# A change to a kernel

A Trainium2 kernel in raw Bass. Each change is traced through the code before it is run; then its result is given, and at the end why.

## The inputs

From the reference program:

~~~python
D_MODEL = 1024
BATCH = 1
SEQ = 256
DEPTH = 2
N_MIXERS = 3
BLOCK = 128
RMS_EPS = 1e-6
SWA_HEADS = 16
SWA_KV_HEADS = 2
SWA_HEAD_DIM = 64
SWA_WINDOW = 128
REL_BUCKETS = 32
REL_MAX_DIST = 128
SB_HEADS = 16
SB_HEAD_DIM = 64
MLA_HEADS = 16
MLA_NOPE_DIM = 64
MLA_ROPE_DIM = 32
MLA_V_DIM = 64
MLA_Q_RANK = 384
MLA_KV_RANK = 256
ROPE_THETA = 10000.0
FFN_DIM = 2816
N_EXPERTS = 8
TOP_K = 2
EXPERT_DIM = 3584
kernel_name = 'hybrid_swa_stickbreak_mla_moe_trunk'
_drawn_inputs = setup_inputs
def setup_inputs(seed: int = 0) -> dict:
    key = jax.random.key(seed)
    ks = jax.random.split(key, 24)
    f32 = jnp.float32
    nA, nB, nC = _n_layers_of(0), _n_layers_of(1), _n_layers_of(2)
    n_dense, n_moe = len(range(0, DEPTH, 2)), len(range(1, DEPTH, 2))
    def w(k, shape, fan_in):
        return jax.random.normal(k, shape, f32) * (fan_in ** -0.5)
    def gain(k, shape):
        return 1.0 + 0.02 * jax.random.normal(k, shape, f32)
    qkv_a = (SWA_HEADS + 2 * SWA_KV_HEADS) * SWA_HEAD_DIM
    mla_down = MLA_Q_RANK + MLA_KV_RANK + MLA_ROPE_DIM
    return {
        'x': jax.random.normal(ks[0], (BATCH, SEQ, D_MODEL), f32),
        'rel_bias': 0.5 * jax.random.normal(ks[1], (REL_BUCKETS, SWA_HEADS), f32),
        'attn_norm': gain(ks[2], (DEPTH, D_MODEL)),
        'ffn_norm': gain(ks[3], (DEPTH, D_MODEL)),
        'final_norm': gain(ks[4], (D_MODEL,)),
        'swa_w_qkv': w(ks[5], (nA, D_MODEL, qkv_a), D_MODEL),
        'swa_b_qkv': 0.02 * jax.random.normal(ks[6], (nA, qkv_a), f32),
        'swa_sinks': 0.5 * jax.random.normal(ks[7], (nA, SWA_HEADS), f32),
        'swa_w_o': w(ks[8], (nA, SWA_HEADS * SWA_HEAD_DIM, D_MODEL), SWA_HEADS * SWA_HEAD_DIM),
        'sb_w_qkv': w(ks[9], (nB, D_MODEL, 3 * SB_HEADS * SB_HEAD_DIM), D_MODEL),
        'sb_w_o': w(ks[10], (nB, SB_HEADS * SB_HEAD_DIM, D_MODEL), SB_HEADS * SB_HEAD_DIM),
        'mla_w_down': w(ks[11], (nC, D_MODEL, mla_down), D_MODEL),
        'mla_q_norm': gain(ks[12], (nC, MLA_Q_RANK)),
        'mla_w_uq': w(ks[13], (nC, MLA_Q_RANK, MLA_HEADS * (MLA_NOPE_DIM + MLA_ROPE_DIM)), MLA_Q_RANK),
        'mla_kv_norm': gain(ks[14], (nC, MLA_KV_RANK)),
        'mla_w_ukv': w(ks[15], (nC, MLA_KV_RANK, MLA_HEADS * (MLA_NOPE_DIM + MLA_V_DIM)), MLA_KV_RANK),
        'mla_w_o': w(ks[16], (nC, MLA_HEADS * MLA_V_DIM, D_MODEL), MLA_HEADS * MLA_V_DIM),
        'ffn_w_gate': w(ks[17], (n_dense, D_MODEL, FFN_DIM), D_MODEL),
        'ffn_w_up': w(ks[18], (n_dense, D_MODEL, FFN_DIM), D_MODEL),
        'ffn_w_down': w(ks[19], (n_dense, FFN_DIM, D_MODEL), FFN_DIM),
        'moe_router': w(ks[20], (n_moe, D_MODEL, N_EXPERTS), D_MODEL),
        'moe_w_gate': w(ks[21], (n_moe, N_EXPERTS, D_MODEL, EXPERT_DIM), D_MODEL),
        'moe_w_up': w(ks[22], (n_moe, N_EXPERTS, D_MODEL, EXPERT_DIM), D_MODEL),
        'moe_w_down': w(ks[23], (n_moe, N_EXPERTS, EXPERT_DIM, D_MODEL), EXPERT_DIM),
    }
def setup_inputs(seed=0):
    import zlib
    import numpy as np
    out = dict(_drawn_inputs(seed))
    spreads = {}
    factors = {'final_norm': 2.872, 'swa_sinks': 5.349}
    for name, (base, spread) in spreads.items():
        noise = np.random.default_rng([zlib.crc32(name.encode()), seed]).standard_normal(out[name].shape)
        drawn = base * np.exp(spread * noise) if base else spread * noise
        out[name] = __import__('jax').numpy.asarray(drawn.astype(out[name].dtype))
    for name, factor in factors.items():
        out[name] = (out[name] * factor).astype(out[name].dtype)
    return out
~~~

## The kernel

This version passes the check below. Parts that the changes do not touch are left out, as marked.

~~~python
from contextlib import ExitStack
import numpy as np
import concourse.bass as bass
from concourse import mybir
F32 = mybir.dt.float32
F32R = mybir.dt.float32r
I32 = mybir.dt.int32
U32 = mybir.dt.uint32
ALU = mybir.AluOpType
ACT = mybir.ActivationFunctionType
AX = mybir.AxisListType
P = 128
SEQ, D = 256, 1024
TB = SEQ // P
DT = D // P
HALF = 512
DH = D // HALF
# ... lines 18 to 21 left out
GROUP = 4
# ... lines 23 to 27 left out
QUAD = 32
GROUPS = P // QUAD
CHUNKS = 3
CAP = CHUNKS * QUAD
# ... lines 32 to 34 left out
SPAN_TILES = SPAN // P
OUT = D // GROUPS
SLOTS = 8
SLOT = EDIM
# ... lines 39 to 52 left out
HALF_T = DT // 2
# ... lines 54 to 63 left out
        kind, b = name[1:]
        return kind != "down" and b < FFN_BLOCKS - 1 and (kind, b) != ("gate", 0)
    return name in (("q1", 1), ("k1", 0), ("k1", 1))
def unit_ends():
    ends, at = [], {}
    def add(name, *keys):
# ... lines 70 to 74 left out
    for kind, b in block_order(FFN_BLOCKS):
# ... lines 76 to 113 left out
    for tb in range(TB):
# ... lines 115 to 132 left out
        self.at, self.fills, self.frees, self.next = {}, [0] * 8, [0] * 8, 0
    def use(self, key, bank=None, counted=True):
        if bank is None:
            bank = self.next
            self.next = (bank + 1) % 8
        self.at[key] = (bank, self.fills[bank], self.frees[bank])
        self.fills[bank] += 1
        self.frees[bank] += counted
LAST = H // GROUP - 1
def plan():
# ... lines 143 to 171 left out
    for tb, bank in enumerate((4, 5)):
        u.use(("wo0", 0, tb), bank)
    u.use(("oT0", 1), 6)
    for tb, bank in enumerate((2, 7)):
# ... lines 176 to 186 left out
        for kind in ("gate", "up"):
# ... lines 188 to 194 left out
    for tb in range(TB):
# ... lines 196 to 211 left out
        for tb in range(TB):
# ... lines 213 to 215 left out
    for dh in range(DH):
        for tb in range(TB):
            u.use(("wo1", dh, tb), (4, 5, 0, 1)[2 * dh + tb])
    transposed("xT", (2, 3, 6, 7))
    u.use("quad logits", 4)
    u.use("logits", 5)
    u.use("places", 0)
    u.use(("first gather", 0), 1)
    u.use(("first gather", 1), 5)
    u.use("first slots", 7)
    fills, frees = list(u.fills), list(u.frees)
    for kind in ("g", "u"):
        for b in range(2 * CHUNKS):
            u.use((kind, b), b)
        if kind == "g":
# ... lines 231 to 243 stand in the diff
    def __init__(self, engine, sem):
        self.engine, self.sem, self.n, self.i, self.each = engine, sem, 0, None, 0
    def mark(self, instruction):
        instruction.then_inc(self.sem, 1)
        self.n += 1
    def settle(self):
        self.engine.wait_ge(self.sem, self.n if self.i is None else self.i * self.each + self.n)
# ... lines 251 to 256 left out
def build(nc, a):
    ctx = ExitStack()
    with ctx:
        def sb(name, shape, dt=F32):
            return ctx.enter_context(nc.sbuf_tensor(name, shape, dt))
        def sem(name):
            return ctx.enter_context(nc.semaphore(name))
        unit_size = HALF_T * HALF
        raw_area = sb("raw_area", [P, RAW * unit_size])
        x = sb("x", [P, TB, D])
        h = sb("h", [P, TB, D])
        qT = sb("qT", [P, FT, SEQ])
        kv_area = sb("kv_area", [P, 4096])
# ... lines 270 to 277 left out
        gain_row = sb("gain_row", [P, D])
# ... lines 279 to 287 left out
        sumsq = sb("sumsq", [P, TB, DH])
# ... lines 289 to 300 left out
        picks = sb("picks", [P, 12, TB])
        crowd = sb("crowd", [P, 8])
        posm = sb("posm", [P, TB, E])
        comb = sb("comb", [P, TB, E])
        pcol = sb("pcol", [P, TB, 1])
        top = sb("top", [P, TB, E])
# ... lines 307 to 317 stand in the diff
        with nc.sbuf_tensor("split_area", [P, split_size + input_size + 6 * HALF], F32R) as split_area:
            pass
        late_area = sb("late_area", [P, split_size + input_size + 6 * HALF])
        def place_of(area, n):
            return area[:, n * unit_size:(n + 1) * unit_size].rearrange("p (t n) -> p t n", t=HALF_T)
# ... lines 323 to 325 left out
        inT = split_area[:, split_size:split_size + input_size].rearrange("p (a t s) -> p a t s", a=2, t=DT)
# ... lines 327 to 329 left out
        slots = [area[:, n * SLOT:(n + 1) * SLOT] for area in (raw_area, late_area) for n in range(SLOTS // 2)]
        first_rows = gain_row[0:2 * DT, HALF + SEQ:HALF + SEQ + P]
        minus_ones = early_area[:, 0:P]
        other_rows = early_area[0:OTHERS, P:2 * P]
        router = early_area[:, :].rearrange("p (t e) -> p t e", t=DT)
        ident = ident_tile[:, :]
        tri = consts[:, C_TRI:C_TRI + P]
        before = consts[:, C_BEFORE:C_BEFORE + P]
# ... lines 338 to 341 left out
        bias_mask = kv_area[:, :].rearrange("p (h k) -> p h k", h=H)
# ... lines 343 to 345 left out
        gains = [c for n in range(2) for c in (first_columns[:, n * DT:(n + 1) * DT],
                                               columns[:, QKV_TILES + n * DT:QKV_TILES + (n + 1) * DT])]
# ... lines 348 to 357 left out
        kT = kv_area[:, 0:2048].rearrange("p (t s) -> p t s", t=FT)
        v_sb = kv_area[:, 2048:4096].rearrange("p (t s) -> p t s", t=TB)
# ... lines 360 to 372 left out
        act_up = work[:, 0:CHUNKS * SPAN].rearrange("p (c f) -> p c f", c=CHUNKS)
        w0 = CHUNKS * SPAN
        place = work[:, w0:w0 + TB * CAP].rearrange("p (t s) -> p t s", t=TB)
        w0 += TB * CAP
        x_gained = [work[:, w0 + n * HALF:w0 + (n + 1) * HALF] for n in range(TB)]
        w0 = (SLOTS // 2) * SLOT
        gathered = late_area[:, w0:w0 + DT * CAP].rearrange("p (t s) -> p t s", t=DT)
# ... lines 380 to 400 stand in the diff
        high_done = sem("high_done")
        low_done = sem("low_done")
        units_used = sem("units_used")
        minus_sinks_ready = sem("minus_sinks_ready")
        first_biases_ready = sem("first_biases_ready")
# ... lines 406 to 436 left out
        h_ready = sem("h_ready")
# ... lines 438 to 457 left out
        h_stored = sem("h_stored")
        weights_ready = sem("weights_ready")
        rows_gathered = sem("rows_gathered")
        slots_ready = sem("slots_ready")
        pool_steps = sem("pool_steps")
# ... lines 463 to 468 left out
        def begin(pe, key, i=None):
            b, _, n = USES[key]
            if looped(key):
                pe.wait_ge(psum_free[b], i * FREES[b] + n)
            elif n > 0:
                pe.wait_ge(psum_free[b], n)
            return bank[:, b, :]
        def filled(ins, key):
            ins.then_inc(psum_full[USES[key][0]], 1)
        def full(eng, key, i=None):
            b, n, _ = USES[key]
            eng.wait_ge(psum_full[b], i * FILLS[b] + (n + 1) if looped(key) else n + 1)
            return bank[:, b, :]
        def freed(ins, key):
            ins.then_inc(psum_free[USES[key][0]], 1)
        def taken(eng, key, i=None):
            b, _, n = USES[key]
            eng.wait_ge(psum_free[b], i * FREES[b] + (n + 1) if looped(key) else n + 1)
# ... lines 487 to 498 left out
        for kind in ("gate", "up"):
            for n in range(2):
                narrow[AT[("ffn", kind, FFN_BLOCKS - 1)] + n] = FFN - (FFN_BLOCKS - 1) * HALF
        def make_high(act, n):
# ... lines 503 to 507 left out
            nc.scalar.copy(high[n % SPLIT][:, :, 0:c], raw[r][:, :, 0:c]).then_inc(high_done, 1)
        def make_high_halves(act, n):
            r, c = n % RAW, narrow.get(n, HALF)
            act.wait_ge(raw_full[r], 16)
            for part, signal in ((0, half_high), (1, high_done)):
                tiles = slice(part * HALF_T // 2, (part + 1) * HALF_T // 2)
                nc.scalar.copy(high[n % SPLIT][:, tiles, 0:c], raw[r][:, tiles, 0:c]).then_inc(signal, 1)
        def make_low_halves(dve, n, halves):
            r, c = n % RAW, narrow.get(n, HALF)
            for part, made, signal in ((0, half_high, half_low), (1, high_done, low_done)):
                dve.wait_ge(made, halves if part == 0 else n + 1)
# ... lines 519 to 551 left out
        def _(sp):
            for tb in range(TB):
                sp.dma_start(x[:, tb, :], a["x"][0, tb * P:(tb + 1) * P, :]).then_inc(x_loaded[tb], 16)
            def load(n, dst, src):
                if n >= RAW:
                    sp.wait_ge(low_done, n - RAW + 1)
                sp.dma_start(dst, src).then_inc(raw_full[n % RAW], 16)
            def row_half(n, w, k, c0, c1):
                r0 = k * HALF_T * P
# ... lines 561 to 570 left out
            def quarters(n, w, c0):
                for k in range(2):
                    for dh in range(DH):
                        m, r0, lo = n + DH * k + dh, k * HALF_T * P, c0 + dh * HALF
                        load(m, raw[m % RAW][:, :, :],
                             w[r0:r0 + HALF_T * P, lo:lo + HALF].rearrange("(t p) n -> p t n", p=P))
            def rows(n, w, r0, r1):
# ... lines 578 to 583 left out
            sp.dma_start(consts[:, P:C_COLS], a["consts"][:, P:C_COLS]).then_inc(consts_loaded, 16)
            deep_half(AT["q0"] + 2, w, HALF)
            sp.wait_ge(rows_stored, 16)
            sp.dma_start(hankel,
                         bass.AP(bias_dram, 1, [[1, P], [2 * WINDOW, H], [1, WINDOW]])).then_inc(hankel_loaded, 16)
            deep_half(AT["q0"] + 3, w, HALF + SEQ)
            quarters(AT["wo0"], a["swa_w_o"][0], 0)
            for kind, b in block_order(FFN_BLOCKS):
# ... lines 592 to 594 left out
                else:
                    (rows if kind == "down" else columns)(AT[("ffn", kind, b)], a["ffn_w_" + kind][0], lo, hi)
# ... lines 597 to 599 left out
            quarters(AT["v1"], a["sb_w_qkv"][0], 2 * D)
            quarters(AT["wo1"], a["sb_w_o"][0], 0)
            def slot_clear(m):
                if m < SLOTS // 2:
                    last = -(-(m + 1) * SLOT // unit_size)
                    sp.wait_ge(low_done, N_MOE - RAW + last)
                else:
                    full(sp, ("wo1", 0 if m == SLOTS // 2 else DH - 1, TB - 1))
            def expert_loads(e, i):
                for m in range(LOADS):
                    if m >= SLOTS:
                        load_used(sp, m - SLOTS, 0 if i is None else i)
                    elif i is None:
                        slot_clear(m)
                    else:
                        load_used(sp, m - SLOTS + LOADS, i - 1)
# ... lines 616 to 623 stand in the diff
                    w = a["moe_w_down"][0][bass.ds(e, 1), r0:r0 + SPAN, :].rearrange("o f d -> (o f) d")
                    middle = SPAN_TILES // 2 * P
                    half = w[middle:middle + P, part * HALF:(part + 1) * HALF]
                    tiles = w[0:middle, :] if part == 0 else w[middle + P:SPAN, :]
                    if part == 1:
                        sp.dma_start(slot[:, 0:HALF], half).then_inc(arrived, 16)
                    c0 = part * HALF
                    sp.dma_start(slot[:, c0:c0 + middle * D // P].rearrange("p (t n) -> p t n", n=D),
                                 tiles.rearrange("(t p) n -> p t n", p=P)).then_inc(arrived, 16)
                    if part == 0:
                        sp.dma_start(slot[:, SLOT - HALF:SLOT], half).then_inc(arrived, 16)
            expert_loads(0, None)
            with sp.Fori(1, E) as i:
                expert_loads(i, i)
            sp.wait_ge(items_ready, 1)
            items = sp.value_load(n_items[0:1, 0:1], min_val=E, max_val=PASSES * E)
            with sp.If(items > E):
                with sp.Fori(E, items, E) as before_pass:
                    with sp.Fori(0, E) as e:
                        expert_loads(e, before_pass + e)
            sp.wait_ge(summed, (items - 1) * SUMS + SUM_STARTS)
            for tb in range(TB):
                sp.dma_start(x[:, tb, :], sum_rows(tb * P, (tb + 1) * P)).then_inc(x_back, 16)
            for tb in range(TB):
                for dh in range(DH):
                    if dh == 0:
                        sp.wait_ge(h_ready, TB * DH * (len(NORMS) - 1 - LATE) + tb + 1)
                    else:
                        sp.wait_ge(half_scaled, tb + 1)
                    cols = slice(dh * HALF, (dh + 1) * HALF)
                    sp.dma_start(a["out"][0, tb * P:(tb + 1) * P, cols], h[:, tb, cols]).then_inc(stored, 16)
            sp.wait_ge(stored, 16 * TB * DH)
        @block.gpsimd
        def _(pool):
# ... lines 658 to 663 left out
            taken(pool, "bias rows")
# ... lines 665 to 672 left out
            for n in range(2):
                heads = slice(n * H // 2, (n + 1) * H // 2)
# ... lines 675 to 680 left out
            taken(pool, "columns")
# ... lines 682 to 686 left out
            nc.gpsimd.tensor_tensor(router[:, :, 0:E], router[:, :, 0:E],
                                    gains[3].unsqueeze(2).to_broadcast([P, DT, E]), ALU.mult).then_inc(router_ready, 1)
            for n in range(FT):
                pool.wait_ge(fail_ready, n + 1)
                if n >= 2:
                    for half in range(2):
                        full(pool, ("z", n - 2, half))
# ... lines 694 to 711 stand in the diff
                pool.wait_ge(summed, i * SUMS + SUM_STARTS)
                for c in range(CHUNKS):
                    if c != 1:
                        taken(pool, ("y", c // 2), i)
                    pool.sem_inc(pool_steps, 1)
                    pool.indirect_dma_start(out=sum_dram[:, :],
                                            out_offset=bass.IndirectOffsetOnAxis(slot_row[c][:, 0:1], 0),
                                            in_=y_sb[:, c, :], in_offset=None, compute_op=ALU.add).then_inc(summed, 16)
            rows_for_next(items - 1)
            pool.wait_ge(gain_loaded, 16 * (len(NORMS) - LATE))
            pool.wait_ge(x_added, DH)
            nc.gpsimd.tensor_tensor(x_gained[0], x[:, 0, HALF:D], gain_row[:, HALF:D], ALU.mult).then_inc(half_gained[0], 1)
        @block.scalar
        def _(act):
            def load_gain(k):
                name, layer = NORMS[k]
                row = a[name].rearrange("(o d) -> o d", o=1) if layer is None else a[name][layer:layer + 1]
                if k > LATE:
                    act.wait_ge(h_ready, TB * DH * (k - LATE))
                act.dma_start(gain_row[:, :], row.to_broadcast([P, D])).then_inc(gain_loaded, 16)
# ... lines 732 to 734 left out
            steps = Steps(act, act_steps)
            def added(name):
                return lambda tb, dh: taken(act, (name, dh, tb))
# ... lines 738 to 783 left out
            def input_part_high(name, j):
                b = full(act, (name, j))
                nc.scalar.copy(inT_high[:, 2 * j:2 * j + 2, :].rearrange("p t s -> p (t s)"), b).then_inc(input_high_ready, 1)
# ... lines 787 to 858 left out
            def ffn_high(b):
# ... lines 860 to 868 left out
                nc.scalar.copy(hidden(b)[0], f_prod[:, 0:cols]).then_inc(f_high_ready, 1)
# ... lines 870 to 929 left out
            def routed_part(j):
                b = full(act, ("xT", j))
                freed(nc.scalar.copy(routed[:, 2 * j:2 * j + 2, :].rearrange("p t s -> p (t s)"), b), ("xT", j))
            norm(3, added("wo1"), lambda: (routed_part(1), routed_part(3)))
            nc.scalar.preload_act_table(ACT.Exp)
            load_gain(4)
# ... lines 936 to 955 stand in the diff
                item(i)
            k = len(NORMS) - 1
            nc.scalar.preload_act_table(ACT.Sqrt)
            for n in range(TB * DH):
                act.wait_ge(x_added, n + 1)
                squares(n // DH, n % DH)
            act.wait_ge(total_sq_ready, TB * (k + 1))
            nc.scalar.activation(root[:, :], total_sq[:, :], ACT.Sqrt, scale=1.0 / D, bias=eps[:, :]).then_inc(root_ready, TB)
            act.wait_ge(rstd_ready, 1)
            for tb in range(TB):
                act.wait_ge(half_gained[tb], 1)
                nc.scalar.mul(h[:, tb, HALF:D], x_gained[tb], rstd[:, k, tb:tb + 1]).then_inc(half_scaled, 1)
        @block.vector
        def _(dve):
            V = nc.vector
            steps = Steps(dve, dve_steps)
# ... lines 972 to 976 left out
            def add_to_x(key, tb, dh, i=None, scale=None):
                b = full(dve, key, i)
                part = x[:, tb, dh * HALF:(dh + 1) * HALF]
                if scale is None:
                    ins = V.tensor_tensor(part, part, b, ALU.add)
                else:
                    ins = V.scalar_tensor_tensor(part, b, scale, part, ALU.mult, ALU.add)
                freed(ins, key)
# ... lines 985 to 988 left out
            def norm(k, name=None, unit=None):
                def sum_of_halves(tb, sums):
                    dve.wait_ge(sumsq_ready, sums)
                    V.tensor_tensor(total_sq[:, tb:tb + 1], sumsq[:, tb, 0:1], sumsq[:, tb, 1:2],
                                    ALU.add).then_inc(total_sq_ready, 1)
# ... lines 994 to 999 left out
                def scaled(tb, halves=range(DH)):
                    for dh in halves:
                        cols = slice(dh * HALF, (dh + 1) * HALF)
                        V.scalar_tensor_tensor(h[:, tb, cols], x[:, tb, cols], rstd[:, k, tb:tb + 1], gain_row[:, cols],
                                               ALU.mult, ALU.mult).then_inc(h_ready, 1)
# ... lines 1005 to 1028 left out
            def input_part_low(name, j):
                inputs[0] += 1
                dve.wait_ge(input_high_ready, inputs[0])
                part = slice(2 * j, 2 * j + 2)
# ... lines 1033 to 1043 left out
            def row_scales(k, unit=None):
                dve.wait_ge(sumsq_ready, TB * DH * (k + 1))
                V.tensor_tensor(total_sq[:, :], sumsq[:, :, 0], sumsq[:, :, 1], ALU.add).then_inc(total_sq_ready, TB)
# ... lines 1047 to 1051 left out
                V.tensor_tensor(diagonal, ident.unsqueeze(1).to_broadcast([P, TB, P]),
                                rstd[:, k, :].unsqueeze(2).to_broadcast([P, TB, P]), ALU.mult).then_inc(diagonal_ready, 1)
# ... lines 1054 to 1059 left out
            def late_norm(k, name, unit, early, scales=(None, None)):
                def add(dh, tb):
# ... lines 1062 to 1104 left out
            V.tensor_scalar(minus_sinks[:, :].rearrange("p (g f j) -> p g f j", g=H // GROUP, f=2),
                            sinks[:, :].rearrange("p (g j f) -> p g f j", g=H // GROUP, f=2),
                            -1.0, None, ALU.mult).then_inc(minus_sinks_ready, 1)
            spread_scales(0)
            b = full(dve, "columns")
            V.tensor_scalar(first_biases[:, :], b[:, 0:2], SCALE, None, ALU.mult).then_inc(first_biases_ready, 1)
# ... lines 1111 to 1121 left out
            def biased(g):
# ... lines 1123 to 1125 left out
                for kind, c0, c1 in (("s1", 0, 2 * P), ("s0", 2 * P, 3 * P)):
                    for half in range(2):
                        first = GROUP * g + half
# ... lines 1129 to 1156 left out
            V.tensor_tensor(qT[:, 0:2, :], b.rearrange("p (t s) -> p t s", t=2), by_token(spread),
                            ALU.mult).then_inc(first_queries_ready, 1)
# ... lines 1159 to 1199 left out
            for kind, b in block_order(FFN_BLOCKS):
                if whole_depth(("ffn", kind, b)):
                    for c in range(2):
                        cols = slice(c * HALF, (c + 1) * HALF)
                        n = AT[("ffn", kind, b)] + c
                        if kind == "gate":
                            halves_added(("fg", b, c), n, f_gate[:, cols])
                            gate = f_gate[:, cols].rearrange("p (t s) -> p t s", t=2)
                            V.tensor_tensor(gate, gate, by_token(spread), ALU.mult).then_inc(gate_scaled, 1)
                        else:
# ... lines 1210 to 1213 left out
                            V.tensor_tensor(f_prod[:, cols], f_silu[:, cols], f_up[:, cols], ALU.mult).then_inc(prod_ready, 1)
# ... lines 1215 to 1236 left out
                elif kind == "down" and b < FFN_BLOCKS - 2:
                    ffn_low(b + 1)
                    if b == 1:
                        V.tensor_scalar(mask_scale[:, :], ident, -MASKED, None, ALU.mult).then_inc(masks_ready, 1)
# ... lines 1241 to 1244 left out
            for j in range(FT // 2):
                if j >= 2:
                    sums = head_sums[j % 2]
                    halves_added(("q1", j), AT["q1"] + j, sums)
                    V.scalar_tensor_tensor(qT[:, 2 * j:2 * j + 2, :], sums.rearrange("p (t s) -> p t s", t=2), SCALE,
                                           by_token(spread), ALU.mult, ALU.mult).then_inc(heads_ready, 1)
# ... lines 1251 to 1257 left out
            def keys_scaled(j):
                V.tensor_tensor(kT[:, 2 * j:2 * j + 2, :], head_sums[j % 2].rearrange("p (t s) -> p t s", t=2),
                                by_token(spread), ALU.mult).then_inc(heads_ready, 1)
# ... lines 1261 to 1311 left out
            def link(ins):
                steps.mark(ins)
                steps.settle()
# ... lines 1315 to 1326 left out
            freed(V.tensor_tensor(logits, b[:, 0:TB * E].rearrange("p (t e) -> p t e", t=TB), wide(rstd[:, 3, :]), ALU.mult),
                  "logits")
            taken(dve, "logits")
            for tb in range(TB):
                ins = V.max(top[:, tb, :], logits[:, tb, :])
            link(ins)
            for tb in range(TB):
                ins = V.max_index(top_at[:, tb, :], top[:, tb, :], logits[:, tb, :])
            link(ins)
            link(V.tensor_copy(R[2], top_at[:, :, :]))
# ... lines 1337 to 1340 left out
            link(ins)
            V.tensor_tensor(R[6], R[1], R[4], ALU.add).then_inc(picks_ready, 1)
            last_scaled[1]()
            b = full(dve, "places")
            link(V.scalar_tensor_tensor(posm[:, :, :], b[:, 0:TB * E].rearrange("p (t e) -> p t e", t=TB), 1.0, R[6],
                                        ALU.add, ALU.mult))
            for tb in range(TB):
                ins = V.tensor_scalar(place[:, tb, :], iota[:, 1:CAP + 1], posm[:, tb, 0:1], None, ALU.is_equal)
            ins.then_inc(place_ready, 1)
            last_scaled[2]()
            def choose(e):
                steps.mark(V.tensor_copy(pcol[:, :, :], posm[:, :, e]))
                steps.settle()
                for tb in range(TB):
                    ins = V.tensor_scalar(place[:, tb, :], iota[:, 1:CAP + 1], pcol[:, tb, :], None, ALU.is_equal)
# ... lines 1356 to 1370 stand in the diff
                link(V.tensor_tensor(slot_spare[:, :], slot_spare[:, :], slot_rows, ALU.add))
                for c in range(CHUNKS):
                    V.tensor_copy(slot_row[c][:, :], slot_spare[:, c:c + 1]).then_inc(slots_ready, 1)
                here = posm[:, :, bass.ds(i & (E - 1), 1)]
                steps.mark(V.tensor_scalar(here, here, -float(CAP), None, ALU.add))
# ... lines 1376 to 1383 stand in the diff
                    weight = slot_sum[:, b // 2, 1:2]
                    freed(V.scalar_tensor_tensor(swiglu_part(b), p[:, 0:PART], weight, swiglu_part(b), ALU.mult, ALU.mult),
                          ("u", b))
# ... lines 1387 to 1393 stand in the diff
                for c in range(CHUNKS):
                    ins = V.tensor_scalar(place_back[:, c, :], iota, slot_token[:, c:c + 1], None, ALU.is_equal)
                ins.then_inc(place_back_ready, 1)
                dve.wait_ge(x_back, 16 * TB)
                for tb in range(TB):
                    dve.wait_ge(scattered, tb + 1)
                    for dh in range(DH):
                        first = tb * GROUPS + 2 * dh
                        part = x[:, tb, dh * HALF:(dh + 1) * HALF].rearrange("p (q n) -> p q n", q=2)
                        V.tensor_tensor(part, part, bank[:, first:first + 2, 0:OUT], ALU.add).then_inc(x_added, 1)
            ins = V.tensor_reduce(crowd[:, 0:1], b[:, TB * E:(TB + 1) * E], axis=AX.X, op=ALU.max)
            freed(ins, "places")
            taken(dve, "places")
            for n in range(1, PASSES):
                V.tensor_scalar(crowd[:, n:n + 1], crowd[:, 0:1], float(n * CAP), float(E), ALU.is_gt, ALU.mult)
            link(V.memset(crowd[:, PASSES:PASSES + 1], float(E)))
            link(V.tensor_reduce(crowd[:, PASSES + 1:PASSES + 2], crowd[:, 1:PASSES + 1], axis=AX.X, op=ALU.add))
            V.tensor_copy(n_items[:, :], crowd[:, PASSES + 1:PASSES + 2]).then_inc(items_ready, 1)
            dve.wait_ge(gap_exp, 1)
            link(V.tensor_scalar(K[6], K[5], 1.0, None, ALU.add))
            link(V.reciprocal(K[7], K[6]))
            link(V.tensor_tensor(K[8], K[5], K[7], ALU.mult))
            link(V.tensor_tensor(R[7], R[1], wide(K[7]), ALU.mult))
# ... lines 1417 to 1427 stand in the diff
                steps.loop(i, 7)
                item(i)
                steps.end()
            steps.after(items - 1)
            last_rows_added()
            k = len(NORMS) - 1
            dve.wait_ge(gain_loaded, 16 * (k - LATE + 1))
            dve.wait_ge(x_added, TB * DH)
            V.tensor_tensor(x_gained[1], x[:, 1, HALF:D], gain_row[:, HALF:D], ALU.mult).then_inc(half_gained[1], 1)
            dve.wait_ge(sumsq_ready, len(NORM_ORDER) * (k + 1))
            V.tensor_tensor(total_sq[:, :], sumsq[:, :, 0], sumsq[:, :, 1], ALU.add).then_inc(total_sq_ready, TB)
# ... lines 1439 to 1441 left out
            for tb in range(TB):
                V.scalar_tensor_tensor(h[:, tb, 0:HALF], x[:, tb, 0:HALF], rstd[:, k, tb:tb + 1], gain_row[:, 0:HALF],
                                       ALU.mult, ALU.mult).then_inc(h_ready, 1)
        @block.tensor
        def _(pe):
            def mm(out, lhsT, rhs, start, stop, **kw):
                return nc.tensor.matmul(out, lhsT, rhs, start=start, stop=stop, **kw)
# ... lines 1449 to 1454 left out
            def product(out, left, right, start, stop, **kw):
                mm(out, left[0], right[0], start, False, **kw)
# ... lines 1457 to 1593 left out
            def keys_and_values_flipped():
# ... lines 1595 to 1597 left out
                for tb in range(TB):
                    ins = mm(b[:, tb * P:(tb + 1) * P], kv_rows[:, tb, 0:KV * HD], flip, tb == 0, tb == TB - 1,
                             skip_group_check=True)
# ... lines 1601 to 1700 left out
            def ffn_down(b):
                n0 = AT[("ffn", "down", b)]
                pe.wait_ge(f_low_ready, b + 1)
                for k in range(end(("ffn", "down", b)) - n0 + 1):
# ... lines 1705 to 1707 left out
                    steps = [(tb, s, dh) for tb in range(TB) for s in range(2) for dh in range(DH)]
                    if b == FFN_BLOCKS - 1:
                        steps = [(tb, s, dh) for dh in range(DH) for tb in range(TB) for s in range(2)]
                    for tb, s, dh in steps:
                        key = ("fy", dh, tb)
                        first = b == 0 and k == 0 and s == 0
# ... lines 1714 to 1738 left out
            def sb_scores(n):
# ... lines 1740 to 1748 left out
                for half in range(2):
                    diagonal = z[half].rearrange("p (k s) -> p k s", k=TB)[:, :, 0:P]
                    ins = mm(diagonal, mask_scale[:, :], mask_tri[:, :].unsqueeze(1).to_broadcast([P, TB, P]), False, False,
                             skip_group_check=True)
# ... lines 1753 to 1825 left out
            for dh in range(DH):
                for tb in range(TB):
                    taken(pe, ("wo1", dh, tb))
                    for t in range(dh * HALF_T, (dh + 1) * HALF_T):
                        key = ("xT", t // 2)
                        b = begin(pe, key) if tb == 0 and t % 2 == 0 else bank[:, USES[key][0], :]
                        c = t % 2 * SEQ + tb * P
                        ins = nc.tensor.transpose(b[:, c:c + P], x[:, tb, t * P:(t + 1) * P], ident)
                        if tb == TB - 1 and t % 2 == 1:
                            filled(ins, key)
            pe.wait_ge(router_ready, 1)
            b = begin(pe, "quad logits")
            for t in range(DT):
                if t % 2 == 0:
                    taken(pe, ("xT", t // 2))
                j = t % 4
                ins = mm(b[j * QUAD:(j + 1) * QUAD, 0:SEQ], router[:, t, :], routed[:, t, :], t < 4, t >= 4,
                         skip_group_check=True)
            filled(ins, "quad logits")
            b = begin(pe, "logits")
            taken(pe, "quad logits")
            for tb in range(TB):
                ins = mm(b[:, tb * E:(tb + 1) * E], quad_logits[:, tokens(tb)], fold, tb == 0, tb == TB - 1,
                         skip_group_check=True)
            filled(ins, "logits")
            keep_clock("places", 1)
            pe.wait_ge(picks_ready, 1)
            chosen = route[:, 6, :, :].rearrange("p t e -> p (t e)")
            b = begin(pe, "places")
# ... lines 1855 to 1880 stand in the diff
                    for c in range(CHUNKS):
                        ins = mm(b[quad(c), 0:3], place[:, tb, quad(c)], token[:, tb, :], tb == 0, tb == TB - 1,
                                 skip_group_check=True)
                filled(ins, key)
            def load(m, i):
                pe.wait_ge(load_full[m % SLOTS], i * LANDED[-1] + LANDED[m // SLOTS])
                return slots[m % SLOTS]
# ... lines 1888 to 1890 left out
            def gate_or_up(kind, m0, i):
                def part(b, t, w):
                    key = (kind, b)
                    out = begin(pe, key, i) if t == 0 else bank[:, USES[key][0], :]
                    w = w.rearrange("p (b j f) -> p j b f", j=GROUPS, f=QUAD)
                    for j in range(GROUPS):
                        ins = mm(out[quad(j), 0:PART].rearrange("p (b f) -> p b f", f=QUAD), gathered[:, t, quad(b // 2)],
                                 w[:, j, b % 2 * BLOCKS // 2:(b % 2 + 1) * BLOCKS // 2, :], t == 0, t == DT - 1,
                                 skip_group_check=True)
                    if t == DT - 1:
                        filled(ins, key)
                    return ins
                joint = DT if kind == "g" else DT - 2
                for t in range(joint):
                    w = load(m0 + t, i)
                    for b in range(2 * CHUNKS):
                        ins = part(b, t, w)
                    load_done(ins, m0 + t)
                last = [(t, load(m0 + t, i)) for t in range(joint, DT)]
                for b in range(2 * CHUNKS):
                    for t, w in last:
                        ins = part(b, t, w)
                        if b == 2 * CHUNKS - 1:
                            load_done(ins, m0 + t)
            def expert_down(i):
                for j in range(GROUPS):
                    m = 2 * DT + 2 * j
                    w = [load(m, i), None]
                    for s in range(SPAN_TILES):
                        if s == SPAN_TILES // 2:
                            w[1] = load(m + 1, i)
                        for c in range(CHUNKS):
                            n = j * SPAN_TILES + s
                            if n % (BLOCKS // 2) == 0:
                                pe.wait_ge(hidden_ready, i * (2 * CHUNKS) + (2 * c + n // (BLOCKS // 2) + 1))
                            first, final = (j, s) == (0, 0), (j, s) == (GROUPS - 1, SPAN_TILES - 1)
                            key = ("y", c // 2)
                            out = begin(pe, key, i) if first and c != 1 else bank[:, USES[key][0], :]
                            cols = slice(c % 2 * OUT, (c % 2 + 1) * OUT)
                            for q in range(GROUPS):
                                part, c0 = divmod(s * D + q * OUT, SLOT)
                                ins = mm(out[quad(q), cols], hidden_turned[:, c, n * QUAD:(n + 1) * QUAD], w[part][:, c0:c0 + OUT],
                                         first and c != 1, final, skip_group_check=True)
                            if final and c > 0:
                                filled(ins, key)
# ... lines 1936 to 1945 stand in the diff
                slot_sums("next", i)
                gate_or_up("u", DT, i)
                expert_down(i)
            def last_scattered(i):
# ... lines 1950 to 1957 stand in the diff
                            ins = mm(bank[:, tb * GROUPS + q, 0:OUT], place_back[quad(q), c, tokens(tb)],
                                     y_sb[quad(q), c, :], c == 0, c == CHUNKS - 1, skip_group_check=True)
                    ins.then_inc(scattered, 1)
            keep_clock(("first gather", 1), 1)
            pe.wait_ge(place_ready, 1)
            first_gather()
            pe.wait_ge(weights_ready, 1)
            slot_sums("first slots")
# ... lines 1966 to 1972 stand in the diff
INPUTS = ["x", "rel_bias", "attn_norm", "ffn_norm", "final_norm", "swa_w_qkv", "swa_b_qkv", "swa_sinks", "swa_w_o",
          "sb_w_qkv", "sb_w_o", "ffn_w_gate", "ffn_w_up", "ffn_w_down", "moe_router", "moe_w_gate", "moe_w_up",
          "moe_w_down"]
def kernel(**inputs):
    import concourse.bacc as bacc
# ... lines 1978 to 1982 left out
    a = {name: nc.dram_tensor(f"in_{name}", v.shape, F32, kind="ExternalInput").ap() for name, v in arrays.items()}
    a["out"] = nc.dram_tensor("result", (1, SEQ, D), F32, kind="ExternalOutput").ap()
# ... lines 1985 to 1987 left out
~~~

## The check

Each version is built for the chip and then run in the instruction-level simulator with its race detector on. The run must end, and the outputs must be finite and agree with the reference within bounds. A version can fail by a data race, a semaphore race, a deadlock, NaN or inf, wrong values, a read of memory that it has not written, or a refusal by the build. The simulator fills memory that was never written with NaN and refuses most reads of bytes that still belong to an earlier tile.

## Change 1, to the kernel above

~~~diff
--- before.py
+++ after.py
@@ -231,13 +231,11 @@
             u.use("next", 7)
     for n in range(2):
         u.use(("y", n), 6 + n)
-    u.use(("gather", 0), 1)
-    u.use(("gather", 1), 5)
     fills = [b - a for a, b in zip(fills, u.fills)]
     frees = [b - a for a, b in zip(frees, u.frees)]
     return u.at, fills, frees
 USES, FILLS, FREES = plan()
-IN_LOOP = {"g", "u", "y", "next", "gather"}
+IN_LOOP = {"g", "u", "y", "next"}
 def looped(key):
     return (key if isinstance(key, str) else key[0]) in IN_LOOP
 class Steps:
@@ -307,11 +305,13 @@
         top_at = sb("top_at", [P, TB, E], U32)
         token = sb("token", [P, TB, 3])
         next_slots = sb("next_slots", [P, 3])
+        next_sum = sb("next_sum", [P, CHUNKS, 3])
         slot_sum = sb("slot_sum", [P, CHUNKS, 3])
+        quarter = sb("quarter", [P, CHUNKS])
         slot_spare = sb("slot_spare", [P, CHUNKS])
         slot_row = [sb(f"slot_row{c}", [P, 1], I32) for c in range(CHUNKS)]
         slot_token = sb("slot_token", [P, CHUNKS])
-        next_token = sb("next_token", [P, 1], I32)
+        next_row = [sb(f"next_row{c}", [P, 1], I32) for c in range(CHUNKS)]
         n_items = sb("n_items", [P, 1], I32)
         split_size = 2 * SPLIT * unit_size
         input_size = 2 * DT * SEQ
@@ -380,21 +380,25 @@
         w0 = split_size + input_size
         hidden_turned = late_area[:, w0:w0 + CHUNKS * SPAN].rearrange("p (c f) -> p c f", c=CHUNKS)
         y_sb = qT[:, 0:CHUNKS, 0:OUT]
-        h_rows = kv_area[0:CAP, 0:D]
+        h_rows = kv_area[:, 0:CHUNKS * OUT].rearrange("p (c n) -> p c n", c=CHUNKS)
         quad_logits = kv_area[:, D:D + SEQ]
         place_back = kv_area[:, D:D + CHUNKS * SEQ].rearrange("p (c s) -> p c s", c=CHUNKS)
         slot_rows = consts[:, C_SLOT:C_SLOT + CHUNKS]
         minus_slot_rows = consts[:, C_SLOT + CHUNKS:C_SLOT + 2 * CHUNKS]
         bank = ctx.enter_context(nc.psum_tensor("bank", [P, 8, HALF], F32))
         bias_dram = nc.dram_tensor("bias_dram", [H, 2 * WINDOW], F32)
-        h_dram = nc.dram_tensor("h_dram", [SEQ, D], F32)
+        h_dram = nc.dram_tensor("h_dram", [SEQ * GROUPS, OUT], F32)
         sum_dram = nc.dram_tensor("sum_dram", [(SEQ + CAP) * GROUPS, OUT], F32)
+        def whole_rows(dram, r0, r1):
+            return dram[r0 * GROUPS:r1 * GROUPS, :].rearrange("(r q) n -> r (q n)", q=GROUPS)
         def sum_rows(r0, r1):
-            return sum_dram[r0 * GROUPS:r1 * GROUPS, :].rearrange("(r q) n -> r (q n)", q=GROUPS)
+            return whole_rows(sum_dram, r0, r1)
         load_full = [sem(f"load_full{n}") for n in range(SLOTS)]
         loads_used = sem("loads_used")
         scattered = sem("scattered")
         hidden_ready = sem("hidden_ready")
+        next_rows_ready = sem("next_rows_ready")
+        gathered_ready = sem("gathered_ready")
         x_added = sem("x_added")
         place_back_ready = sem("place_back_ready")
         raw_full = [sem(f"raw_full{n}") for n in range(RAW)]
@@ -616,8 +620,8 @@
                     slot, arrived = slots[m % SLOTS], load_full[m % SLOTS]
                     if m < 2 * DT:
                         kind, t = ("gate", "up")[m // DT], m % DT
-                        src = a["moe_w_" + kind][0][bass.ds(e, 1), t * P:(t + 1) * P, :].rearrange("o d f -> (o d) f")
-                        sp.dma_start(slot, src).then_inc(arrived, 16)
+                        src = a["moe_w_" + kind][0][bass.ds(e, 1), :, :].rearrange("o (q t f) n -> t (o q) f n", q=GROUPS, t=DT)
+                        sp.dma_start(slot, src[t]).then_inc(arrived, 16)
                         continue
                     j, part = (m - 2 * DT) // 2, m % 2
                     r0 = j * SPAN
@@ -694,18 +698,18 @@
                 nc.gpsimd.tensor_copy(fail_high[n % 2], soft[n % 2]).then_inc(fail_high_ready, 1)
             for tb in range(TB):
                 pool.wait_ge(h_ready, (tb + 1) * DH)
-                rows = slice(tb * P, (tb + 1) * P)
-                pool.dma_start(h_dram[rows, :], h[:, tb, :]).then_inc(h_stored, 16)
+                pool.dma_start(whole_rows(h_dram, tb * P, (tb + 1) * P), h[:, tb, :]).then_inc(h_stored, 16)
                 pool.dma_start(sum_rows(tb * P, (tb + 1) * P), x[:, tb, :]).then_inc(summed, 16)
             pool.dma_start(sum_rows(SEQ, SEQ + CAP), x[0:CAP, 0, :]).then_inc(summed, 16)
             pool.wait_ge(h_stored, 16 * TB)
             pool.wait_ge(items_ready, 1)
             items = pool.value_load(n_items[0:1, 0:1], min_val=E, max_val=PASSES * E)
             def rows_for_next(i):
-                taken(pool, "next", i)
-                pool.sem_inc(pool_steps, 1)
-                pool.indirect_dma_start(out=h_rows, out_offset=None, in_=h_dram[:, :],
-                                        in_offset=bass.IndirectOffsetOnAxis(next_token[0:CAP, 0:1], 0)).then_inc(rows_gathered, 16)
+                pool.wait_ge(next_rows_ready, i * CHUNKS + CHUNKS)
+                for c in range(CHUNKS):
+                    pool.sem_inc(pool_steps, 1)
+                    pool.indirect_dma_start(out=h_rows[:, c, :], out_offset=None, in_=h_dram[:, :],
+                                            in_offset=bass.IndirectOffsetOnAxis(next_row[c][:, 0:1], 0)).then_inc(rows_gathered, 16)
             with pool.Fori(0, items - 1) as i:
                 rows_for_next(i)
                 pool.wait_ge(slots_ready, i * CHUNKS + CHUNKS)
@@ -936,20 +940,17 @@
             act.wait_ge(gap_ready, 1)
             nc.scalar.activation(picks[:, 5, :], picks[:, 4, :], ACT.Exp).then_inc(gap_exp, 1)
             nc.scalar.preload_act_table(ACT.Silu)
-            def gathered_part(name, i=None):
-                b = full(act, (name, 0), i)
-                freed(nc.scalar.copy(gathered[:, 0:4, :], b[:, 0:4 * CAP].rearrange("p (t s) -> p t s", t=4)), (name, 0))
             def item(i):
                 for b in range(2 * CHUNKS):
                     p = full(act, ("g", b), i)
                     freed(nc.scalar.activation(swiglu_part(b), p[:, 0:PART], ACT.Silu), ("g", b))
-                gathered_part("gather", i)
                 act.wait_ge(summed, i * SUMS + SUM_STARTS)
                 p = full(act, ("y", 0), i)
                 freed(nc.scalar.copy(y_sb[:, 0:2, :], p.rearrange("p (c n) -> p c n", c=2)), ("y", 0))
                 p = full(act, ("y", 1), i)
                 freed(nc.scalar.copy(y_sb[:, 2, :], p[:, 0:OUT]), ("y", 1))
-            gathered_part("first gather")
+            b = full(act, ("first gather", 0))
+            freed(nc.scalar.copy(gathered[:, 0:4, :], b[:, 0:4 * CAP].rearrange("p (t s) -> p t s", t=4)), ("first gather", 0))
             act.wait_ge(items_ready, 1)
             items = act.value_load(n_items[0:1, 0:1], min_val=E, max_val=PASSES * E)
             with act.Fori(0, items) as i:
@@ -1356,15 +1357,15 @@
                 ins.then_inc(place_ready, 1)
             def choose_weights(e):
                 V.tensor_copy(token[:, :, 1:2], comb[:, :, e]).then_inc(weights_ready, 1)
-            def gathered_part(name, i=None):
-                b = full(dve, (name, 1), i)
-                freed(V.tensor_copy(gathered[:, 4:8, :], b[:, 0:4 * CAP].rearrange("p (t s) -> p t s", t=4)), (name, 1))
+            def slots_spread():
+                steps.settle()
+                for j in range(GROUPS):
+                    for c in range(CHUNKS):
+                        ins = V.tensor_copy(next_sum[j * QUAD:(j + 1) * QUAD, c, :], next_slots[c * QUAD:(c + 1) * QUAD, :])
+                link(ins)
             def item(i):
                 dve.wait_ge(summed, i * SUMS + SUM_STARTS)
-                for j in range(GROUPS):
-                    for c in range(CHUNKS):
-                        ins = V.tensor_copy(slot_sum[j * QUAD:(j + 1) * QUAD, c, :], next_slots[c * QUAD:(c + 1) * QUAD, :])
-                link(ins)
+                link(V.tensor_copy(slot_sum[:, :, :], next_sum[:, :, :]))
                 link(V.tensor_tensor(slot_spare[:, :], slot_sum[:, :, 2], minus_slot_rows, ALU.mult))
                 link(V.scalar_tensor_tensor(slot_spare[:, :], slot_sum[:, :, 0], float(GROUPS), slot_spare[:, :],
                                             ALU.mult, ALU.add))
@@ -1376,8 +1377,12 @@
                 choose(bass.ds((i + 1) & (E - 1), 1))
                 choose_weights(bass.ds((i + 1) & (E - 1), 1))
                 p = full(dve, "next", i)
-                steps.mark(V.tensor_copy(next_slots[0:CAP, :], p[0:CAP, 0:3]))
-                freed(V.tensor_copy(next_token[0:CAP, :], p[0:CAP, 0:1]), "next")
+                freed(V.tensor_copy(next_slots[0:CAP, :], p[0:CAP, 0:3]), "next")
+                taken(dve, "next", i)
+                slots_spread()
+                for c in range(CHUNKS):
+                    V.scalar_tensor_tensor(next_row[c][:, :], next_sum[:, c, 0:1], float(GROUPS), quarter[:, c:c + 1],
+                                           ALU.mult, ALU.add).then_inc(next_rows_ready, 1)
                 for b in range(2 * CHUNKS):
                     p = full(dve, ("u", b), i)
                     taken(dve, ("g", b), i)
@@ -1387,7 +1392,10 @@
                     taken(dve, ("u", b), i)
                     V.transpose(hidden_turned[:, b // 2, b % 2 * PART:(b % 2 + 1) * PART],
                                 swiglu_part(b)).then_inc(hidden_ready, 1)
-                gathered_part("gather", i)
+                dve.wait_ge(rows_gathered, i * (16 * CHUNKS) + 16 * CHUNKS)
+                for c in range(CHUNKS):
+                    V.transpose(gathered[:, :, c * QUAD:(c + 1) * QUAD],
+                                h_rows[:, c, :].rearrange("p (t f) -> p t f", t=DT)).then_inc(gathered_ready, 1)
             def last_rows_added():
                 link(V.tensor_scalar(slot_token[:, :], slot_sum[:, :, 2], -float(SEQ), float(SEQ), ALU.mult, ALU.add))
                 link(V.tensor_tensor(slot_token[:, :], slot_token[:, :], slot_sum[:, :, 0], ALU.add))
@@ -1417,11 +1425,13 @@
             link(V.tensor_tensor(R[8], R[4], wide(K[8]), ALU.mult))
             link(V.tensor_tensor(comb[:, :, :], R[7], R[8], ALU.add))
             choose_weights(slice(0, 1))
-            gathered_part("first gather")
+            b = full(dve, ("first gather", 1))
+            freed(V.tensor_copy(gathered[:, 4:8, :], b[:, 0:4 * CAP].rearrange("p (t s) -> p t s", t=4)), ("first gather", 1))
             b = full(dve, "first slots")
-            steps.mark(V.tensor_copy(next_slots[0:CAP, :], b[0:CAP, 0:3]))
-            steps.settle()
-            freed(V.tensor_copy(next_token[0:CAP, :], b[0:CAP, 0:1]), "first slots")
+            freed(V.tensor_copy(next_slots[0:CAP, :], b[0:CAP, 0:3]), "first slots")
+            taken(dve, "first slots")
+            slots_spread()
+            link(V.tensor_tensor(quarter[:, :], slot_rows, minus_slot_rows, ALU.add))
             dve.wait_ge(items_ready, 1)
             items = dve.value_load(n_items[0:1, 0:1], min_val=E, max_val=PASSES * E)
             with dve.Fori(0, items) as i:
@@ -1855,26 +1865,19 @@
             mm(b[:, 0:2 * E], before, chosen, True, False, skip_group_check=True)
             mm(b[:, E:3 * E], ones[:, :], chosen, False, False, skip_group_check=True)
             filled(mm(b[:, 2 * E:3 * E], ones[:, :], chosen[:, 0:E], False, True, skip_group_check=True), "places")
+            def quad(j):
+                return slice(j * QUAD, (j + 1) * QUAD)
             def first_gather():
-                for q in range(2):
-                    pe.wait_ge(h_ready, TB + 1 + q)
-                    b = begin(pe, ("first gather", q))
+                pe.wait_ge(h_ready, TB + DH * TB)
+                for part in range(2):
+                    b = begin(pe, ("first gather", part))
                     for n in range(4):
                         for tb in range(TB):
-                            t = 4 * q + n
-                            ins = mm(b[:, n * CAP:(n + 1) * CAP], h[:, tb, t * P:(t + 1) * P], place[:, tb, :],
-                                     tb == 0, tb == TB - 1)
-                    filled(ins, ("first gather", q))
-            def transposed_rows(i):
-                pe.wait_ge(rows_gathered, i * 16 + 16)
-                for q in range(2):
-                    b = begin(pe, ("gather", q), i)
-                    for n in range(4):
-                        t = 4 * q + n
-                        ins = nc.tensor.transpose(b[:, n * CAP:(n + 1) * CAP], h_rows[:, t * P:(t + 1) * P], ident[0:CAP, 0:CAP])
-                    filled(ins, ("gather", q))
-            def quad(j):
-                return slice(j * QUAD, (j + 1) * QUAD)
+                            t = 4 * part + n
+                            for q in range(GROUPS):
+                                ins = mm(b[quad(q), n * CAP:(n + 1) * CAP], h[:, tb, q * OUT + t * QUAD:q * OUT + (t + 1) * QUAD],
+                                         place[:, tb, :], tb == 0, tb == TB - 1, skip_group_check=True)
+                    filled(ins, ("first gather", part))
             def slot_sums(key, i=None):
                 b = begin(pe, key, i)
                 for tb in range(TB):
@@ -1936,10 +1939,11 @@
                         if s == SPAN_TILES // 2:
                             load_done(ins, m)
                     load_done(ins, m + 1)
-                    if j == 1:
-                        transposed_rows(i)
-            def item(i):
-                begin(pe, ("g", 1), i)
+            def item(i, first=False):
+                if first:
+                    taken(pe, ("first gather", 0))
+                else:
+                    pe.wait_ge(gathered_ready, i * CHUNKS)
                 gate_or_up("g", 0, i)
                 pe.wait_ge(place_ready, i + 2)
                 pe.wait_ge(weights_ready, i + 2)
@@ -1950,8 +1954,8 @@
                 pe.wait_ge(place_back_ready, 1)
                 for n in range(2):
                     taken(pe, ("y", n), i)
-                for q in range(2):
-                    taken(pe, ("gather", q), i)
+                for b in range(2 * CHUNKS):
+                    taken(pe, ("u", b), i)
                 for tb in range(TB):
                     for c in range(CHUNKS):
                         for q in range(GROUPS):
@@ -1966,7 +1970,7 @@
             pe.wait_ge(items_ready, 1)
             items = pe.value_load(n_items[0:1, 0:1], min_val=E, max_val=PASSES * E)
             for e in range(E - 1):
-                item(e)
+                item(e, e == 0)
             with pe.Fori(E - 1, items) as i:
                 item(i)
             last_scattered(items - 1)
~~~

### Trace

1. The diff, in order.
 - `plan()`: drops the `gather` keys from banks 1 and 5 and from `IN_LOOP`.
 - Buffers: adds `next_sum`, `quarter` and three `next_row`; drops `next_token`.
 - Views: `h_rows` becomes [128, 3, 256]; `h_dram` becomes 1024 rows of 256; `whole_rows` is new; semaphores `next_rows_ready` and `gathered_ready` are new.
 - SP: gate and up loads take rows in the order (q t f).
 - Pool: three indirect gathers per item instead of one.
 - ScalarE: the loop's `gathered_part` goes; the first copy is inlined.
 - VectorE: `slots_spread`, `next_row` and three transposes into `gathered` replace its `gathered_part`.
 - PE: `first_gather` works by quadrant with a new `h_ready` wait; `transposed_rows` goes; `item` takes `first`; `last_scattered` waits on `u`.

2. Bank counts. Without `gather`, banks 0 to 5 each have one `g` and one `u` use per item, so two fills and two frees. For `g`, `begin` waits for `i * FREES[b] + n`. ScalarE frees `g` after the Silu, VectorE frees `u` after its multiply. Item 1 on bank 5 waits for 2 frees beyond the starting count, and both exist. Counts agree.

3. Layout. `src` is "o (q t f) n -> t (o q) f n" with q=4, t=8, f=32, so partition q*32+f of load t holds weight row q*256+t*32+f. Does `gathered` match? `h_rows` partition q*32+s of chunk c holds quarter q of slot s's row, and a 32x32 block transpose gives `gathered[q*32+f, t, c*32+s]` = h[token, q*256+t*32+f]. The first gather uses columns `q*OUT + t*QUAD`, which is the same. The source of the DMA is [4, 32, 3584] against a slot of [128, 3584]; the element counts agree, 458752 each, and the Trainium skill does not say that the shapes must be equal. This stays a small doubt.

4. Row indices. A filled slot's `slot_row` is 4*token + `minus_slot_rows` + `slot_rows`, and it addresses `sum_dram` at quarter q of the token, so `quarter = slot_rows + minus_slot_rows` is q. `next_row` is then 4*token+q, at most 1023; an empty slot reads row q, which exists. `quarter` is written under `link` before the loop. `next_sum` is written on all four quadrants and three chunks from `next_slots[0:96]`, whose copy is covered by `taken(dve, ...)`. Each of these has a writer before its reader.

5. Reuse of `gathered`. The transposes follow `full(dve, ("u", b), i)` for b up to 5. The tensor-engine page states that matmuls complete in program order, so bank 5's last `u` matmul ends after every read of `gathered` in that item. PE's item 1 waits for `gathered_ready` 3, item 7 for 21; VectorE adds 3 per item. Closed.

6. Reuse of `h_rows`. Pool's gather for item i+1 waits for `next_rows_ready` at (i+1)*3+3, which VectorE raises only after the previous item's three transposes have been issued. Is the last transpose known complete? PE's next item needs `gathered_ready` before its `g` and slot sums, and VectorE's `full(dve, "next", i+1)` stands behind those, so yes.

7. PSUM in `first_gather`. For each n, tb=0 starts all four quadrants and tb=1 adds. The PSUM page says a first matmul clears flags over bank x written quadrants only; the groups of one quadrant follow one another, n=0 being finished before n=1 starts. Values survive. Four groups of 96 columns are 384, inside 512.

8. Item 0's start. `taken(pe, ("first gather", 0))` covers ScalarE's half. VectorE's half (t=4 to 7) sits in bank 5, and `begin` of `("g", 5)` at t=0 waits for that free before t=4 is reached. Closed.

9. The new wait in `first_gather`: `pe.wait_ge(h_ready, TB + DH * TB)`. With TB=2 and DH=2 that is 2+4=6. Where do six increments come from? The printed producers are `scaled`, one increment per (tb, dh), so 4 for a norm, and the final loop `h[:, tb, 0:HALF]` with 2. Which norms run `scaled` before this point?

10. Fixing the count from the consumers.
 - Pool stores the normalized h of norm 3 after `h_ready` at `(tb + 1) * DH`, that is 2 and 4.
 - The removed PE lines waited for `TB + 1 + q`, that is 3 and 4, for both halves of that same h.
 - SP's output waits for `TB * DH * (len(NORMS) - 1 - LATE) + tb + 1`, and ScalarE's `load_gain(4)` waits for `TB * DH * (4 - LATE)` before it overwrites `gain_row`.
 - Two layers give two attention norms and two FFN norms, with the final norm as k=4. For Pool's 4 to mean norm 3's complete h, no earlier norm may have incremented, so LATE is 3: `load_gain(4)` waits for 4, SP for 5 and 6.
 The line that sets LATE is left out, but these four waits fit only that value. So before the expert loop `h_ready` ends at 4.

11. Following 6. Increments 5 and 6 come from VectorE's last loop, which stands after `dve.wait_ge(x_added, TB * DH)`. `x_added` comes from `last_rows_added`, after `scattered`, which PE raises in `last_scattered`, after all items. PE reaches no item before `first_gather` returns. VectorE meanwhile blocks at `full(dve, ("first gather", 1))`, and ScalarE at `full(act, ("first gather", 0))`; neither fill is ever issued. The cycle is PE to VectorE to PE, independent of timing. Item loads on SP also stall once their slots are full.

12. The removed block in `last_scattered`: `taken` on `("u", b)` for six banks replaces the gather waits; the scatter writes all eight banks, and the `y` waits cover 6 and 7. It closes, though the run does not reach it.

13. Weighing. The layout, row indices, bank counts and buffer reuse hold. The source shape of the weight DMA is an open minor doubt. The wait for 6 on a semaphore that can hold only 4 there is certain on every schedule and comes before any expert work, so a hang at `first_gather` is the forecast.

Verdict before the run: it deadlocks (chance of passing: 4 in 100).

### Result

The version deadlocked.

~~~text
DeadlockException: Deadlock detected!
simulate(): machine quiescent with 8 timeline(s) still parked — deadlock:
  Core 0: PE waits for DVE, DVE waits for PE.
  The program has branches, so an instruction said to be still to come may never run.
  Core 0: PE is stuck at I-4866 (EventSemaphore, just before kernel.py:1458): h_ready (Sem173) is 4 and must be >= 6. DVE I-2316 (TensorScalarPtr, kernel.py:1453) would add 1, but comes 109 instructions after I-2125, where DVE is stuck; 1 more instruction would add to it.
  Core 0: DVE is stuck at I-2125 (TensorCopy, kernel.py:1429): psum_full5 (Sem133) is 14 and must be >= 15. PE I-4931 (Matmult, kernel.py:1458) would add 1, but comes 64 instructions after I-4866, where PE is stuck; 16 more instructions would add to it.
  Core 0: SP is stuck at I-189 (DMACopy, kernel.py:624): loads_used (Sem108) is 0 and must be >= 1. PE I-4981 (Matmult, kernel.py:1458) would add 1, but comes 99 instructions after I-4866, where PE is stuck; 167 more instructions would add to it.
  Core 0: ACT is stuck at I-1335 (TensorCopy, kernel.py:953): psum_full1 (Sem129) is 22 and must be >= 23. PE I-4898 (Matmult, kernel.py:1458) would add 1, but comes 32 instructions after I-4866, where PE is stuck; 16 more instructions would add to it.
  Core 0: PL is stuck at I-785 (EventSemaphore, just before kernel.py:711): next_rows_ready (Sem111) is 0 and must be >= 3. DVE I-2233 (TensorScalarPtr, kernel.py:1384) would add 1, but comes 62 instructions after I-2125, whe
~~~

## Trying a fix

Steps 9 to 11 found it: PE at I-4866 needs `h_ready` 6, holding 4; the fifth increment, DVE I-2316, follows I-2125, parked on PE's fill of bank 5. A repair must wait for 4, `TB * DH`. The message is cut inside Pool's line.

~~~diff
--- before.py
+++ after.py
@@ -1869,5 +1869,5 @@
                 return slice(j * QUAD, (j + 1) * QUAD)
             def first_gather():
-                pe.wait_ge(h_ready, TB + DH * TB)
+                pe.wait_ge(h_ready, TB * DH)
                 for part in range(2):
                     b = begin(pe, ("first gather", part))
~~~

The run itself shows `h_ready` at 4, so the new wait passes, and it still covers every quarter of both token tiles. Both fills then release ScalarE and VectorE. The expert loop runs for the first time: the seven marks per item still match `steps.loop(i, 7)`, and `next_rows_ready` orders the reuse of `h_rows`. The risks left are the three-dimensional `V.transpose` and values from the reordered weight loads. A pass is likely. Chance of passing: 86 in 100.

The patched version passed the check.

The run confirms that a wait for `TB * DH` ends the deadlock; the patched version was not run on a chip. The patch cures the fault and takes nothing of the change back. It holds the first `tb == 0` matmul until both token tiles are complete, although that matmul reads only tile 0. The printed code shows no other place to mend.

## Why change 1 failed

A wait must not ask for more increments than can be issued without the waiting engine passing that wait; the rule comes from the code and the message. Before the change, the thresholds in `first_gather` stayed within what norm 3 itself supplies, so nothing behind PE's later work was needed. A chip would hang too, because the debugging page lists unsatisfiable semaphore waits as a cause (not run).

The trace in hindsight. The forecast before the run was right, and steps 9 to 11 decided it; the message prints the same numbers and the same PE–VectorE cycle.

Step 10 inferred LATE as 3 from printed waits, its setting being left out; the printed value 4 bears that out. Step 4's reading of `quarter` as q also rests on constants not printed.

The patched version differs only in the one wait in `first_gather`, so it keeps the weight load's source shape doubted in step 3, and the layouts, row indices and waits of steps 2 to 6, 8 and 12. It also keeps the matmul order and start flags of step 7, with `tb` inside `n`. All of these passed the check together; no run tested one of them alone.

To carry over. When a change adds a wait on a cumulative semaphore or alters its threshold, count the increments that can arrive while the engine stands at that wait, and check that none of those needed depends, directly or through other engines, on work that the engine issues after it.
